# A change to a kernel

A Trainium2 kernel in raw Bass. Each change is traced through the code before it is run; then its result is given, and at the end why.

## The inputs

From the reference program:

~~~python
D_MODEL = 1024
BATCH = 1
SEQ = 128
DEPTH = 2
DEC_BATCH = 1
DEC_SEQ = 512
PAST_LEN = 128
GRID_W = 64
N_EVEN = (DEPTH + 1) // 2
N_ODD = DEPTH // 2
EPS = 1e-6
Q_BLOCK = 128
ROPE_BASE = 10000.0
B_HEADS = 8
B_KV_HEADS = 2
B_HEAD_DIM = 64
A_HEADS = 4
A_QK_DIM = 64
A_V_DIM = 128
A_CHUNK = 64
EVEN_IN = B_HEADS * B_HEAD_DIM + 2 * B_KV_HEADS * B_HEAD_DIM + A_HEADS * (2 * A_QK_DIM + 2 * A_V_DIM) + 4 * A_HEADS
EVEN_MIX = B_HEADS * B_HEAD_DIM + A_HEADS * A_V_DIM
C_HEADS = 8
C_Q_LORA = 384
C_KV_LORA = 256
C_NOPE = 64
C_ROPE = 32
C_V = 64
D_RNN = 512
RG_BLOCKS = 8
RG_BW = D_RNN // RG_BLOCKS
RG_C = 8.0
CONV_W = 4
CONV_LEFT = 2
ODD_IN = C_Q_LORA + C_KV_LORA + C_ROPE + 2 * D_RNN
ODD_MIX = C_HEADS * C_V + D_RNN
N_EXPERTS = 16
EXPERT_FF = 512
EC_CAPACITY = 2
kernel_name = 'hybrid_diffusion_prefix_step'
~~~

The reference program's inputs, by name, type and shape:

~~~text
x_prompt: float32 [1, 128, 1024]
x_sample: float32 [1, 512, 1024]
state_mlstm_C: float32 [1, 1, 2, 4, 64, 128]
state_mlstm_n: float32 [1, 1, 2, 4, 64]
state_mlstm_m: float32 [1, 1, 2, 4]
cache_gqa_k: float32 [1, 1, 128, 2, 64]
cache_gqa_v: float32 [1, 1, 128, 2, 64]
cache_mla_ckv: float32 [1, 1, 128, 256]
cache_mla_krope: float32 [1, 1, 128, 32]
state_rglru_h: float32 [1, 1, 2, 512]
c: float32 [1, 1024]
c_ctx: float32 [1024]
norm1_w: float32 [2, 1024]
norm2_w: float32 [2, 1024]
final_norm_w: float32 [1024]
ada_w: float32 [2, 1024, 6144]
ada_b: float32 [2, 6144]
ev_w_in: float32 [1, 1024, 2320]
ev_w_out: float32 [1, 1024, 1024]
gqa_q_norm: float32 [1, 64]
gqa_k_norm: float32 [1, 64]
mlstm_gate_b: float32 [1, 16]
mlstm_norm_w: float32 [1, 512]
od_w_in: float32 [1, 1024, 1696]
od_w_out: float32 [1, 1024, 1024]
mla_q_norm: float32 [1, 384]
mla_kv_norm: float32 [1, 256]
mla_w_uq: float32 [1, 384, 768]
mla_w_ukv: float32 [1, 256, 1024]
rg_conv_w: float32 [1, 4, 512]
rg_conv_b: float32 [1, 512]
rg_wa: float32 [1, 2, 8, 64, 64]
rg_ba: float32 [1, 2, 512]
rg_wx: float32 [1, 2, 8, 64, 64]
rg_bx: float32 [1, 2, 512]
rg_lambda: float32 [1, 2, 512]
router_w: float32 [2, 1024, 16]
exp_w_gate: float32 [2, 16, 1024, 512]
exp_w_up: float32 [2, 16, 1024, 512]
exp_w_down: float32 [2, 16, 512, 1024]
~~~

## The kernel

This version passes the check below. Parts that the changes do not touch are left out, as marked.

~~~python
import itertools
import math
from contextlib import ExitStack
import concourse.bass as bass
from concourse import mybir
F32 = mybir.dt.float32
F32R = mybir.dt.float32r
U32 = mybir.dt.uint32
I32 = mybir.dt.int32
BF16 = mybir.dt.bfloat16
ALU = mybir.AluOpType
ACT = mybir.ActivationFunctionType
AX = mybir.AxisListType
P = 128
D = 1024
KD = D // P
NS, NP = 512, 128
NT = NS + NP
TILES = NT // P
ST = NS // P
PT = ST
# ... lines 22 to 37 left out
NE, FF = 16, 512
CAPS, CAPP = NS * 2 // NE, NP * 2 // NE
CAP = CAPS + CAPP
# ... lines 41 to 50 left out
    def link(self, ins):
        self(ins)
        self.wait()
class Carve:
    def __init__(self, ap, at=0):
        self.ap, self.at = ap, at
# ... lines 57 to 68 left out
def build(nc, A, O):
    ctx = ExitStack()
    with ctx:
        place = {}
        def sb(name, shape, dt=F32):
# ... lines 74 to 94 left out
        xr = sb("xr", [P, TILES, D])
        proj = sb("proj", [P, TILES, PROJ_W])
        ident = sb("ident", [P, P])
        small = sb("small", [P, 640])
        hold = sb("hold", [P, 2, D])
        psum = ctx.enter_context(nc.psum_tensor("psum", [P, 8, 512], F32))
        def bank(n, w=512):
            return psum[:, n, 0:w]
        def keep_busy(pe, n, b):
            for _ in range(n):
                pe.matmul(bank(b, P), ident[:, :], ident[:, :], start=True, stop=True)
# ... lines 106 to 118 left out
        xm = sb("xm", [P, 2, D])
# ... lines 120 to 164 left out
        one = R4(1)
# ... lines 166 to 198 left out
        def values_of(t, lo=0, n=AH):
            return proj[:, t, C_VA + 129 * lo:C_VA + 129 * (lo + n)].rearrange("p (h e) -> p h e", e=AV + 1)
        def front():
# ... lines 202 to 214 left out
            ROWS = 5 * KD
            MODT = (7, 0, 1, 6)
            ssq, rstd = small[:, 0:TILES], small[:, 8:8 + TILES]
# ... lines 218 to 262 left out
            with nc.Block("front") as block:
# ... lines 264 to 332 left out
                def _(pe):
# ... lines 334 to 378 left out
                    def gate(step):
# ... lines 380 to 445 left out
                def _(act):
# ... lines 447 to 476 left out
                    def gate(step):
# ... lines 478 to 499 left out
                    for what, n in plan:
# ... lines 501 to 507 left out
                        elif what == "apply":
# ... lines 509 to 513 left out
                            for k in range(4, KD):
                                ins = act.activation(xm[:, n % 2, k * P:(k + 1) * P], bank(5 + 2 * (n % 2))[:, (k - 4) * P:(k - 3) * P], ACT.Identity,
                                                     scale=modcol[:, 1, k, c:c + 1], bias=modcol[:, 0, k, c:c + 1])
# ... lines 517 to 537 left out
                def _(dve):
                    own = Steps(dve, s["own"])
# ... lines 540 to 561 left out
                    def weights_low(i):
                        raw, high, low = weights[i][0:3]
                        for k in range(0, KD, 2):
                            dve.wait_ge(s["whigh"], 4 * i + k // 2 + 1)
                            dve.tensor_tensor(low[:, k:k + 2, :], raw[:, k:k + 2, :], high[:, k:k + 2, :], ALU.subtract).then_inc(s["wlow"], 1)
# ... lines 567 to 580 left out
                            dve.tensor_scalar(proj[:, t, C_KA:C_KA + 256], src[:, 0:256], AQ ** -0.5, None, ALU.mult).then_inc(s["half"], 1)
                            ins = dve.tensor_copy(values_of(t, 0, 2)[:, :, 0:AV], src[:, 256:512].rearrange("p (h e) -> p h e", e=AV))
                        ins.then_inc(s["dve"], 1)
                    def gate(step):
# ... lines 585 to 616 left out
                            dve.sem_inc(s["S"], 1)
# ... lines 618 to 714 left out
                            dve.sem_inc(s["rows"], 1)
# ... lines 716 to 737 left out
        def mlstm():
# ... lines 739 to 742 left out
            E = s2(2, 2, 4, P)
# ... lines 744 to 756 left out
            sums = steps[:-2] + [(0, ST), (1, ST)]
# ... lines 758 to 763 left out
            with nc.Block("mlstm") as block:
# ... lines 765 to 878 left out
                def _(act):
                    def exponent(i, d):
                        t = order[i]
                        act.wait_ge(s["mask"], 2 * i + d + 1)
                        if i >= 2:
                            act.wait_ge(s["out"], 2 * (i - 2) + d + 1)
                        for n in range(4):
                            r, j = n // 2, n % 2
                            ex = act.activation(E[:, i % 2, d, n, :], psum[:, 2 + d, n * P:(n + 1) * P], ACT.Exp, bias=col(0, d, t, 2 * j + r))
                        ex.then_inc(s["E"], 1)
# ... lines 889 to 925 left out
                def _(dve):
                    own = Steps(dve, s["own"])
# ... lines 928 to 989 left out
                    last = TILES - 1
# ... lines 991 to 1021 left out
        def attention(name, heads, scale, q_of, k_of, v_of, slots, tmp, extra=None, short=0):
            s = {n: sem(f"{name}_{n}") for n in ("s", "max", "p", "sum", "n", "na", "t", "c0", "c1", "o", "out", "own", "halves")}
            extra = extra or {}
            NB = 5
            four = tmp(4, NT)
            Pb = [four[:, n, :] for n in range(4)] + [xm[:, 1, 0:NT]]
            mx, nb, rsum, rr = (small[:, 300 + 8 * i:300 + 8 * i + NB] for i in range(4))
# ... lines 1029 to 1032 left out
            HALF = NT // 2
# ... lines 1034 to 1038 left out
            def rows(u):
# ... lines 1040 to 1050 left out
            with nc.Block(name) as block:
# ... lines 1052 to 1105 left out
                def _(dve):
                    if "vector" in extra:
                        extra["vector"](dve)
                    own = Steps(dve, s["own"])
                    def take(pair):
# ... lines 1111 to 1144 left out
                def _(act):
                    if "scalar" in extra:
                        extra["scalar"](act)
                    for i in range(N + NB - 1):
# ... lines 1149 to 1161 left out
                        if 1 <= i <= N and by_act(i - 1):
                            u = i - 1
                            act.wait_ge(s["sum"], u + 1)
                            act.activation(Pb[u % NB], Pb[u % NB], ACT.Copy, scale=rr[:, u % NB:u % NB + 1]).then_inc(s["na"], 1)
# ... lines 1166 to 1184 left out
        idx = sb("idx", [CAP, NE], I32)
        gate = sb("gate", [CAP, NE])
# ... lines 1187 to 1190 left out
        def out_splits(l, s):
# ... lines 1192 to 1195 left out
            def vector_end(dve):
                for n, k in enumerate(SPLIT_FIRST[l]):
                    dve.wait_ge(s["high"], n + 1)
                    dve.tensor_tensor(wv_low[:, k, :], wv[:, k, :], wv_high[:, k, :], ALU.subtract).then_inc(s["low"], 1)
            return {"scalar_end": scalar_end, "vector_end": vector_end}
        def out_loads(l, w_out, s):
            def issue(sp, scored):
                sp.dma_start(wv, w_out.rearrange("(k p) n -> p k n", p=P)).then_inc(s["w"], 16)
                if l == 0:
                    for cond in range(2):
                        sp.dma_start(hold[:, cond, :], mod_rows[l, cond:cond + 1, 2 * D:3 * D].to_broadcast([P, D])).then_inc(s["gm"], 16)
                for t in range(TILES):
                    if l == 0:
                        sp.wait_ge(scored, TILES * (((t + 1) * D - 1) // NT + 1))
# ... lines 1210 to 1213 left out
                    sp.dma_start(xr[:, t, :], src).then_inc(s["x"], 16)
                if l:
                    for cond in range(2):
                        sp.dma_start(hold[:, cond, :], mod_rows[l, cond:cond + 1, 2 * D:3 * D].to_broadcast([P, D])).then_inc(s["gm"], 16)
# ... lines 1218 to 1224 left out
        NSLOT, NHIGH, HW = 8, 6, 2048
        SLOT_AT = (4, 5, 2, 3, 0, 1, 6, 7)
        span_of = {n: place[n] for n in ("ring", "xT", "xr")}
        assert span_of["xT"] == span_of["ring"] + 4 * 6 * 4096 and span_of["xr"] == span_of["xT"] + 4 * KD * NT
        wraw = [nc.alloc_sbuf_tensor_at(f"wraw{i}", [P, 4096], F32, offset=place["ring"] + 4 * 4096 * SLOT_AT[i]) for i in range(NSLOT)]
        wlow = [nc.alloc_sbuf_tensor_at(f"wlow{i}", [P, 4096], F32R, offset=place["ring"] + 4 * 4096 * SLOT_AT[i]) for i in range(NSLOT)]
        def load_weights(sp, l, m, ready):
            n, e = EXPERT_ORDER[m]
            src = A[EXPERT_W[n]][l, e].rearrange("(p k) n -> p (k n)", p=P)
            sp.dma_start(wraw[m % NSLOT][:, :], src).then_inc(ready[m % NSLOT], 16)
        def expert_semaphores(l):
            return [sem(f"x{l}_w{i}") for i in range(NSLOT)]
        def out_and_route(l, early, ready):
            s = {n: sem(f"o{l}_{n}") for n in ("mods", "mm", "gx", "x", "sq", "root", "own", "xm", "turned", "copied",
                                              "lg", "mx", "ex", "pt", "pown", "recip", "aff", "affT", "top", "it", "st", "row0", "row1", "stp", "rowp",
                                              "whigh", "wlow", "xhigh", "xlow", "mrow", "rwm", "shifted")}
            cs = Carve(projf)
            mods, nw = cs(2, 2, D), cs(D)
            junk = cs(D)
# ... lines 1244 to 1261 stand in the diff
                @block.sync
                def _(sp):
                    for j in range(2):
                        for cond in range(2):
                            at = KD * (2 * j + cond)
                            sp.dma_start(mrows[at:at + KD, :], mod_rows[l, cond, (4 - j) * D:(5 - j) * D].rearrange("(k p) -> k p", p=P)).then_inc(s["mrow"], 16)
                    sp.dma_start(mrows[4 * KD:5 * KD, :], A["norm2_w"][l].rearrange("(k p) -> k p", p=P)).then_inc(s["mrow"], 16)
                    for cond in range(2):
                        for j in range(2):
                            sp.dma_start(mods[:, cond, j, :], mod_rows[l, cond:cond + 1, (3 + j) * D:(4 + j) * D].to_broadcast([P, D])).then_inc(s["mods"], 16)
                    sp.dma_start(nw, A["norm2_w"][l:l + 1, :].to_broadcast([P, D])).then_inc(s["mods"], 16)
                    with nc.allow_non_contiguous_dma(reason="64-byte rows"):
                        sp.dma_start(rw, A["router_w"][l].rearrange("(k p) e -> p k e", p=P)).then_inc(s["mods"], 16)
# ... lines 1275 to 1280 left out
                    sp.dma_start(shift_v.rearrange("p c e -> p (c e)"), shift_rows[l:l + 1].rearrange("a c e -> a (c e)").to_broadcast([P, 2 * NE])).then_inc(s["mrow"], 16)
                    for t in range(ST):
                        sp.wait_ge(s["x"], 2 * (t + 1))
                        sp.dma_start(x_rows[t * P:(t + 1) * P, :], xr[:, t, :]).then_inc(s["st"], 16)
# ... lines 1285 to 1291 stand in the diff
                    sp.wait_ge(s["row1"], 16 * 2)
                    sp.wait_ge(s["stp"], 16)
                    sp.wait_ge(s["rowp"], 16)
                @block.tensor
                def _(pe):
                    def product(t, h, lo=0, hi=KD):
                        u = 2 * t + h
                        if lo == 0 and u >= 4:
                            pe.wait_ge(s["gx"], u - 3)
                        if lo == 0 and h == 0:
                            pe.wait_ge(s["xlow"], t + 1)
                        for at in range(lo, hi):
# ... lines 1304 to 1315 left out
                    def turn(t):
                        pe.wait_ge(s["x"], 2 * (t + 1))
                        for h in range(2):
                            if t >= 1:
                                pe.wait_ge(s["copied"], 2 * (t - 1) + h + 1)
                            for k in range(4):
                                mm = pe.transpose(bank(4 + h)[:, k * P:(k + 1) * P], xr[:, t, (4 * h + k) * P:(4 * h + k + 1) * P], ident[:, :])
                            mm.then_inc(s["turned"], 1)
                    def logits(t):
                        pe.wait_ge(s["copied"], 2 * t + 2)
                        dst = lg[0][:, t * NE:(t + 1) * NE] if t < ST else lg[1]
                        for k in range(KD):
                            mm = pe.matmul(dst, xT[:, k, t * P:(t + 1) * P], rwm[:, t // ST, k, :], start=(k == 0), stop=(k == KD - 1))
                        mm.then_inc(s["lg"], 1)
                    def turn_modulation():
                        pe.wait_ge(s["mrow"], 16 * 5)
                        pe.transpose(bank(6)[:, 0:5 * KD], mrows[0:5 * KD, :], ident[0:5 * KD, 0:5 * KD]).then_inc(s["shifted"], 1)
                    def shift_logits():
                        pe.wait_ge(s["rwm"], 1)
                        shift = mcol[:, 2 * KD:4 * KD].rearrange("p (c k) -> p c k", c=2)
                        for k in range(KD):
                            mm = pe.matmul(bank(6)[0:NE, 64:66], rw[:, k, :], shift[:, :, k], start=(k == 0), stop=(k == KD - 1))
# ... lines 1338 to 1350 stand in the diff
                        if t == 1:
                            shift_logits()
                        if t:
                            logits(t - 1)
                    product(PT, 0, 0, 3)
                    turn(ST - 1)
                    product(PT, 0, 3, 6)
                    logits(ST - 1)
                    product(PT, 0, 6, KD)
# ... lines 1360 to 1374 stand in the diff
                    def residual(t, h):
                        u = 2 * t + h
                        dve.wait_ge(s["mm"], u + 1)
                        dve.tensor_tensor(g, bank(u % 4), hold[:, t // ST, h * 512:(h + 1) * 512], ALU.mult).then_inc(s["gx"], 1)
                        dve.wait_ge(s["gx"], u + 1)
                        dve.tensor_tensor(xr[:, t, h * 512:(h + 1) * 512], xr[:, t, h * 512:(h + 1) * 512], g, ALU.add).then_inc(s["x"], 1)
                        dve.wait_ge(s["x"], u + 1)
                    def norm(t):
                        dve.wait_ge(s["root"], t + 1)
                        own.link(dve.reciprocal(rstd[:, t:t + 1], rstd[:, t:t + 1]))
                        if t >= 2:
                            dve.wait_ge(s[f"row{t % 2}"], 16 * (t // 2))
                        own.link(dve.scalar_tensor_tensor(out=xm[:, t % 2, :], in0=xr[:, t, :], scalar=rstd[:, t:t + 1], in1=mods[:, t // ST, 1, :],
# ... lines 1388 to 1425 stand in the diff
                        dve.tensor_tensor(wv_low[:, k, :], wv[:, k, :], wv_high[:, k, :], ALU.subtract).then_inc(s["wlow"], 1)
                    rows_low(1)
                    dve.wait_ge(early["gm"], 32)
                    dve.wait_ge(early["x"], 16 * TILES)
                    for t in range(ST):
                        residual(t, 0)
                        if 1 <= t < PT:
                            rows_low(t + 1)
                        residual(t, 1)
                        if t == 0:
                            dve.wait_ge(s["mods"], 16 * 6)
                            for cond in range(2):
                                own(dve.scalar_tensor_tensor(out=mods[:, cond, 1, :], in0=mods[:, cond, 1, :], scalar=1.0, in1=nw, op0=ALU.add, op1=ALU.mult))
                            dve.wait_ge(s["shifted"], 1)
                            own.link(dve.tensor_copy(mcol, bank(6)[:, 0:5 * KD]))
                            for cond in range(2):
                                m8 = mcol[:, KD * cond:KD * (cond + 1)]
                                own.link(dve.scalar_tensor_tensor(out=m8, in0=m8, scalar=1.0, in1=mcol[:, 4 * KD:5 * KD], op0=ALU.add, op1=ALU.mult))
                                ins = dve.tensor_tensor(rwm[:, cond], rw, m8.unsqueeze(2).to_broadcast([P, KD, NE]), ALU.mult)
                            ins.then_inc(s["rwm"], 1)
                        norm(t)
                        if t == 1:
                            dve.wait_ge(s["shifted"], 2)
                            dve.tensor_copy(shift_t[0:NE, :], bank(6)[0:NE, 64:66]).then_inc(s["rwm"], 1)
# ... lines 1450 to 1488 stand in the diff
                    def root(t):
                        act.wait_ge(s["x"], 2 * (t + 1))
                        act.activation(junk, xr[:, t, :], ACT.Square, accum_out=ssq[:, t:t + 1]).then_inc(s["sq"], 1)
                        act.wait_ge(s["sq"], t + 1)
                        act.activation(rstd[:, t:t + 1], ssq[:, t:t + 1], ACT.Sqrt, scale=1.0 / D, bias=EPS).then_inc(s["root"], 1)
                    def turn_copy(t):
                        for h in range(2):
                            act.wait_ge(s["turned"], 2 * t + h + 1)
                            if h == 0:
                                act.wait_ge(s["mm"], 2 * t + 2)
# ... lines 1499 to 1505 stand in the diff
                        act.activation(xh[:, t % 2], xT[:, :, t * P:(t + 1) * P], ACT.Copy).then_inc(s["xhigh"], 1)
                    rows_high(0)
                    for k in split_later:
                        act.activation(wv_high[:, k, :], wv[:, k, :], ACT.Copy).then_inc(s["whigh"], 1)
                    rows_high(1)
                    for t in range(TILES):
                        if 1 <= t < PT:
                            rows_high(t + 1)
                        if t:
                            turn_copy(t - 1)
# ... lines 1516 to 1535 stand in the diff
        pick_last, y_high, y_low = ring_r[:, 5120:5760], ring_r[:, 6408:7432], ring_r[:, 2560:3584]
        def last_result(pe, t, b):
            for h in range(2):
                part = slice(h * 512, (h + 1) * 512)
                pe.matmul(bank(b + h), pick_last[0:CAP, t * P:(t + 1) * P], y_high[0:CAP, part], start=True, stop=False)
                mm = pe.matmul(bank(b + h), pick_last[0:CAP, t * P:(t + 1) * P], y_low[0:CAP, part], start=False, stop=True)
            return mm
        def experts(l, ready, following, x_in):
            s = {n: sem(f"x{l}_{n}") for n in ("g2", "gat0", "gat1", "xT", "xH", "xL", "hs", "hid", "hT", "hH", "hL",
                                              "ys", "ye", "sc", "high", "low", "half", "mm", "ids", "idf", "lasthigh", "last")}
            M = len(EXPERT_ORDER)
            cs = Carve(projf)
            g2 = cs(D)
            xg = cs(2, D)
            hid = cs(FF)
            cr = Carve(proj_r, cs.at)
            xgT = cr(2, KD, CAP)
            high = [cr(HW) for _ in range(2)]
            high += [hold_r, xm_r, xr_r[:, TILES * D - HW:]]
# ... lines 1555 to 1559 left out
            def raw_of(m, h):
                return wraw[m % NSLOT][:, h * HW:(h + 1) * HW]
            def low_of(m, h):
                return wlow[m % NSLOT][:, h * HW:(h + 1) * HW]
            with nc.Block(f"experts_{l}") as block:
                @block.sync
# ... lines 1566 to 1572 stand in the diff
                    if following:
                        following["sync_first"](sp)
                    for m in range(NSLOT, M):
                        sp.wait_ge(s["mm"], m - NSLOT + 1)
# ... lines 1577 to 1580 left out
                    sp.dma_start(ids[0:CAP, :], A["token_ids"].to_broadcast([CAP, NT])).then_inc(s["ids"], 16)
                    sp.wait_ge(s["mm"], M)
                    sp.wait_ge(s["sc"], 16 * (NE - 1))
                    for t in range(TILES):
                        sp.dma_start(xr[:, t, :], x_rows[t * P:(t + 1) * P, :]).then_inc(x_in[t], 16)
                @block.gpsimd
                def _(pool):
                    def gather(e):
                        if e >= 2:
                            pool.wait_ge(s["xT"], 2 * (e - 1))
                        pool.indirect_dma_start(xg[0:CAP, e % 2, :], None, xm_rows,
                                                bass.IndirectOffsetOnAxis(ap=idx[:, e:e + 1], axis=0)).then_inc(s[f"gat{e % 2}"], 16)
                    def scatter(e):
                        pool.wait_ge(s["ys"], 2 * (e + 1))
                        if e == 0:
                            pool.wait_ge(s["g2"], 32)
                        pool.tensor_tensor(ye[0:CAP, :], ye[0:CAP, :], g2[0:CAP, :], ALU.mult).then_inc(s["ye"], 1)
# ... lines 1598 to 1609 left out
                def _(pe):
# ... lines 1611 to 1623 left out
                    def into_hidden(e, n):
# ... lines 1625 to 1631 left out
                        for h in range(2):
# ... lines 1633 to 1635 left out
                            if h == 0:
                                mm.then_inc(s["half"], 1)
# ... lines 1638 to 1645 left out
                    def down(e):
# ... lines 1647 to 1650 left out
                        for h in range(2):
# ... lines 1652 to 1655 left out
                            if h == 0:
                                mm.then_inc(s["half"], 1)
# ... lines 1658 to 1675 left out
                def _(act):
                    def weights_high(m):
                        act.wait_ge(ready[m % NSLOT], 16 * (m // NSLOT + 1))
                        for h in range(2):
                            if m >= 3:
                                act.wait_ge(s["mm"] if h else s["half"], m - 2)
                            act.activation(high_of(m, h), raw_of(m, h), ACT.Copy).then_inc(s["high"], 1)
                    def turn_high(e):
                        if e:
                            act.wait_ge(s["mm"], PLACE_OF[1, e - 1] + 1)
                        for h in range(2):
                            act.wait_ge(s["xT"], 2 * e + h + 1)
                            act.activation(xgT[:, 0, 4 * h:4 * h + 4, :], bank(h)[:, 0:4 * CAP].rearrange("p (k c) -> p k c", k=4), ACT.Copy).then_inc(s["xH"], 1)
                    def gate_hidden(e):
# ... lines 1690 to 1692 left out
                        act.activation(hid[0:CAP, :], bank(2)[0:CAP, :], ACT.Silu).then_inc(s["hs"], 1)
                    def hidden_high(e):
# ... lines 1695 to 1697 left out
                        act.activation(hidT[:, 0], bank(6)[:, 0:FB * CAP].rearrange("p (k c) -> p k c", k=FB), ACT.Copy).then_inc(s["hH"], 1)
                    def weigh(e):
# ... lines 1700 to 1702 left out
                        for c in range(2):
                            act.activation(ye[0:CAP, c * 512:(c + 1) * 512], bank(4 + c)[0:CAP, :], ACT.Copy, scale=gate[:, e:e + 1]).then_inc(s["ys"], 1)
# ... lines 1705 to 1723 left out
                        following["scalar_last"](act, s["mm"])
                    for c in range(2):
                        part = slice(c * 512, (c + 1) * 512)
                        act.wait_ge(s["last"], c + 1)
# ... lines 1728 to 1735 stand in the diff
                        for h in range(2):
                            dve.wait_ge(s["xH"], 2 * e + h + 1)
                            dve.tensor_tensor(xgT[:, 1, 4 * h:4 * h + 4, :], bank(h)[:, 0:4 * CAP].rearrange("p (k c) -> p k c", k=4),
                                              xgT[:, 0, 4 * h:4 * h + 4, :], ALU.subtract).then_inc(s["xL"], 1)
                    def hidden_low(e):
                        dve.wait_ge(s["hH"], e + 1)
                        dve.tensor_tensor(hidT[:, 1], bank(6)[:, 0:FB * CAP].rearrange("p (k c) -> p k c", k=FB), hidT[:, 0], ALU.subtract).then_inc(s["hL"], 1)
                    def hidden(e):
# ... lines 1744 to 1751 stand in the diff
                            weights_low(PLACE_OF[2, e - 1])
                            hidden_low(e - 1)
                        if e + 1 < NE:
                            weights_low(PLACE_OF[0, e + 1])
                        hidden(e)
                        if e + 1 < NE:
                            turn_low(e + 1)
                            weights_low(PLACE_OF[1, e + 1])
                    weights_low(PLACE_OF[2, NE - 1])
                    hidden_low(NE - 1)
                    dve.tensor_copy(idf[0:CAP, :], idx[:, NE - 1:NE]).then_inc(s["idf"], 1)
                    dve.wait_ge(s["ids"], 16)
                    dve.wait_ge(s["idf"], 1)
                    dve.tensor_scalar(pick_last[0:CAP, :], ids[0:CAP, :], idf[0:CAP, :], None, ALU.is_equal)
# ... lines 1766 to 1768 left out
                    dve.wait_ge(s["g2"], 32)
                    for c in range(2):
                        part = slice(c * 512, (c + 1) * 512)
                        dve.scalar_tensor_tensor(out=y_last[0:CAP, part], in0=bank(4 + c)[0:CAP, :], scalar=gate[:, NE - 1:NE], in1=g2[0:CAP, part],
                                                 op0=ALU.mult, op1=ALU.mult).then_inc(s["last"], 1)
# ... lines 1774 to 1803 left out
        v2 = [ringf[:, 8192 + 512 * n:8704 + 512 * n] for n in range(TILES)] + [xmf[:, 512:1024]]
# ... lines 1805 to 1810 left out
        ROWS = [("rg_conv_w", 16), ("rg_conv_b", 4), ("rg_ba", 8), ("rg_bx", 8), ("rg_lambda", 8), ("state_rglru_h", 8)]
# ... lines 1812 to 1836 left out
        def odd_ahead():
            s = {n: sem("n1a_" + n) for n in ("rows", "turnrows", "par", "own", "whigh", "w0", "w1", "w2")}
            def sync_first(sp):
                for cond in range(2):
                    sp.dma_start(prow[2 * KD * cond:2 * KD * (cond + 1), :], mod_rows[1, cond, 0:2 * D].rearrange("(k p) -> k p", p=P)).then_inc(s["rows"], 16)
                sp.dma_start(prow[4 * KD:5 * KD, :], A["norm1_w"][1].rearrange("(k p) -> k p", p=P)).then_inc(s["rows"], 16)
# ... lines 1843 to 1860 left out
            def vector_before(dve):
                own = Steps(dve, s["own"])
# ... lines 1863 to 1865 left out
                for c in range(2):
                    scale = par[:, 2 * KD * c + KD:2 * KD * (c + 1)]
                    own(dve.scalar_tensor_tensor(out=scale, in0=scale, scalar=1.0, in1=par[:, 4 * KD:5 * KD], op0=ALU.add, op1=ALU.mult))
                raw, highs, lo = odd_w[1][0:3]
# ... lines 1870 to 1874 left out
        def odd_front(x_in):
# ... lines 1876 to 1879 left out
            ssq, rstd = small[:, 0:TILES], small[:, 8:8 + TILES]
# ... lines 1881 to 1889 left out
            XSPANS = ((0, 3 * P), (3 * P, 2 * P))
# ... lines 1891 to 1928 left out
            with nc.Block("odd_front") as block:
# ... lines 1930 to 1962 left out
                def _(pe):
# ... lines 1964 to 1973 left out
                    def unit(n):
# ... lines 1975 to 1977 left out
                        if what[0] == "x":
                            lo, width = XSPANS[span]
# ... lines 1980 to 2047 left out
                    def keys_values(n):
# ... lines 2049 to 2055 left out
                        for k in range(2):
                            if n < 8:
                                j, c = n // 2, n % 2
                                lo, w = (0, 512) if c == 0 else (512, 256)
# ... lines 2060 to 2094 left out
                def _(act):
# ... lines 2096 to 2112 left out
                    def evict(n):
# ... lines 2114 to 2117 left out
                        lo, width = XSPANS[span]
# ... lines 2119 to 2162 left out
                    def keys_values(n):
                        act.wait_ge(s["kvmm"], n + 1)
                        b = n % 4
                        if n < 8:
                            j, c = n // 2, n % 2
                            lo, w = (0, 512) if c == 0 else (512, 256)
# ... lines 2169 to 2174 left out
                    for what, n in plan:
# ... lines 2176 to 2185 left out
                        elif what == "apply":
# ... lines 2187 to 2190 left out
                            for k in range(4, KD):
                                ins = act.activation(xm[:, n % 2, k * P:(k + 1) * P], bank(5 + 2 * (n % 2))[:, (k - 4) * P:(k - 3) * P], ACT.Identity,
                                                     scale=par[:, c + KD + k:c + KD + k + 1], bias=par[:, c + k:c + k + 1])
# ... lines 2194 to 2251 left out
                def _(dve):
                    own = Steps(dve, s["own"])
# ... lines 2254 to 2264 left out
                    def weights_low(i, lo=0, hi=4):
                        raw, highs, low = odd_w[i][0:3]
                        for n, ((a, b), high) in list(enumerate(highs))[lo:hi]:
                            if i >= 2:
                                dve.wait_ge(s["whigh"], SPLIT_AT[i] - 4 + n + 1)
                            dve.tensor_tensor(low[:, a:b, :], raw[:, a:b, :], high, ALU.subtract).then_inc(s["wlow"], 1)
                    def soft():
# ... lines 2272 to 2341 left out
                            dve.tensor_tensor(xr[:, n, :], xr[:, n, :], psum[:, SEL_BANK[n]:SEL_BANK[n] + 2, :].rearrange("p a n -> p (a n)"), ALU.add).then_inc(s["add"], 1)
# ... lines 2343 to 2400 left out
        def final_norm(x_in):
            s = {n: sem("f_" + n) for n in ("w", "sel", "add", "sq", "root", "recip", "y", "out")}
            cs = Carve(projf)
            nw, junk = cs(D), cs(D)
            ssq, rstd = small[:, 0:TILES], small[:, 8:8 + TILES]
# ... lines 2406 to 2433 left out
                        dve.tensor_tensor(xr[:, t, :], xr[:, t, :], psum[:, SEL_BANK[t]:SEL_BANK[t] + 2, :].rearrange("p a n -> p (a n)"), ALU.add).then_inc(s["add"], 1)
# ... lines 2435 to 2526 left out
~~~

## The check

Each version is built for the chip and then run in the instruction-level simulator with its race detector on. The run must end, and the outputs must be finite and agree with the reference within bounds. A version can fail by a data race, a semaphore race, a deadlock, NaN or inf, wrong values, a read of memory that it has not written, or a refusal by the build. The simulator fills memory that was never written with NaN and refuses most reads of bytes that still belong to an earlier tile.

## Change 1, to the kernel above

~~~diff
--- before.py
+++ after.py
@@ -1244,18 +1244,20 @@
             rw = cs(KD, NE)
             g = cs(512)
             g2 = cs(2, 512)
-            affT = cs(NT)
-            vals, idxf = cs(CAP), cs(CAP)
+            HALF, B0 = NS // 2, 32
+            affT, affP = cs(HALF), cs(P)
+            vals, idxf, back = cs(CAP), cs(CAP), cs(2, CAPS)
             iu = cs(CAP).bitcast(U32)
-            soft = cs(TILES, NE)
+            soft_all, soft_p = cs(2, 2 * B0), cs(1, NE)
+            soft_s = soft_all.rearrange("p j (h x) -> p j h x", h=2)[:, :, :, 0:NE]
+            merged = cs(4, NE)
             mrows, mcol = cs(P), cs(5 * KD)
             rwm, shift_t, shift_v = cs(2, KD, NE), cs(2), cs(2, NE)
             xh = Carve(proj_r, cs.at)(2, KD, P)
             table = small[:, 40:44]
             ssq, rstd, mxs, sums = small[:, 0:5], small[:, 8:13], small[:, 16:21], small[:, 24:29]
             lg = (bank(7)[:, 0:ST * NE], bank(2)[:, 0:NE])
-            affb = (psum[0:NE, 6, :], psum[0:NE, 3, 0:P])
-            trunk = (slice(0, ST), slice(PT, TILES))
+            affb = (psum[0:B0 + NE, 6, 0:HALF], psum[0:NE, 3, 0:P])
             split_later = [k for k in range(KD) if k not in SPLIT_FIRST[l]]
             K_ORDER = list(SPLIT_FIRST[l]) + split_later
             with nc.Block(f"out_{l}") as block:
@@ -1285,7 +1287,7 @@
                         sp.wait_ge(s["xm"], t + 1)
                         sp.dma_start(xm_rows[t * P:(t + 1) * P, :], xm[:, t % 2, :]).then_inc(s[f"row{t % 2}"], 16)
                     sp.wait_ge(s["mm"], 2 * TILES)
-                    for m in range(2, 6):
+                    for m in range(2, 4):
                         load_weights(sp, l, m, ready)
                     sp.wait_ge(s["st"], 16 * ST)
                     sp.wait_ge(s["row0"], 16 * 2)
@@ -1338,13 +1340,17 @@
                         mm.then_inc(s["shifted"], 1)
                     def turn_affinities(c):
                         pe.wait_ge(s["aff"], c + 1)
-                        for t in range(trunk[c].start, trunk[c].stop):
-                            mm = pe.transpose(affb[c][:, (t % ST) * P:(t % ST + 1) * P], soft[:, t, :], ident[:, :])
+                        if c == 0:
+                            for j in range(2):
+                                mm = pe.transpose(affb[0][:, j * P:(j + 1) * P], soft_all[:, j, 0:B0 + NE], ident[:, :])
+                        else:
+                            mm = pe.transpose(affb[1], soft_p[:, 0, :], ident[:, :])
                         mm.then_inc(s["affT"], 1)
                     keep_busy(pe, 6, 7)
-                    turn_modulation()
                     for t in range(ST):
                         product(t, 0)
+                        if t == 0:
+                            turn_modulation()
                         if t:
                             turn(t - 1)
                         product(t, 1)
@@ -1360,15 +1366,23 @@
                     product(PT, 1, 0, 1)
                     turn_affinities(0)
                     product(PT, 1, 1, KD)
-                    keep_busy(pe, 7, 3)
+                    keep_busy(pe, 5, 3)
                     turn(PT)
                     logits(PT)
-                    keep_busy(pe, 9, 3)
+                    keep_busy(pe, 10, 3)
                     turn_affinities(1)
-                    keep_busy(pe, 6, 2)
+                    keep_busy(pe, 5, 7)
                     pe.wait_ge(s["top"], 1)
-                    pe.transpose(bank(4)[0:CAP, 0:NE], idxf[0:NE, :], ident[0:NE, 0:NE])
-                    pe.transpose(bank(4)[0:CAP, NE:2 * NE], vals[0:NE, :], ident[0:NE, 0:NE]).then_inc(s["it"], 1)
+                    for n, a in enumerate((idxf[0:NE, 0:CAPS], vals[0:NE, 0:CAPS])):
+                        mm = pe.transpose(bank(4)[0:CAPS, n * NE:(n + 1) * NE], a, ident[0:NE, 0:NE])
+                    mm.then_inc(s["it"], 1)
+                    for n in range(2):
+                        mm = pe.transpose(bank(5)[0:CAPS, n * NE:(n + 1) * NE], back[B0:B0 + NE, n, :], ident[B0:B0 + NE, B0:B0 + NE])
+                    mm.then_inc(s["it"], 1)
+                    keep_busy(pe, 7, 7)
+                    pe.wait_ge(s["top"], 2)
+                    pe.transpose(bank(0)[0:CAP, 0:NE], idxf[0:NE, :], ident[0:NE, 0:NE])
+                    pe.transpose(bank(0)[0:CAP, NE:2 * NE], vals[0:NE, :], ident[0:NE, 0:NE]).then_inc(s["it"], 1)
                 @block.vector
                 def _(dve):
                     own = Steps(dve, s["own"])
@@ -1388,38 +1402,63 @@
                                                           op0=ALU.mult, op1=ALU.mult))
                         dve.tensor_tensor(xm[:, t % 2, :], xm[:, t % 2, :], mods[:, t // ST, 0, :], ALU.add).then_inc(s["xm"], 1)
                         dve.wait_ge(s["xm"], t + 1)
+                    trunk = ((soft_s, lg[0].rearrange("p (h j e) -> p j h e", h=2, j=2), (2, 2),
+                              rstd[:, 0:ST].rearrange("p (h j) -> p j h", h=2), mxs[:, 0:ST].rearrange("p (h j) -> p j h", h=2), sums[:, 0:ST].rearrange("p (h j) -> p j h", h=2),
+                              shift_v[:, 0:1, :].unsqueeze(1).to_broadcast([P, 2, 2, NE])),
+                             (soft_p, lg[1].rearrange("p (t e) -> p t e", e=NE), (1,),
+                              rstd[:, PT:TILES], mxs[:, PT:TILES], sums[:, PT:TILES], shift_v[:, 1:2, :]))
                     def softmax_start(c):
-                        q, v = trunk[c], lg[c].rearrange("p (t e) -> p t e", e=NE)
-                        dve.wait_ge(s["lg"], q.stop)
+                        soft, v, shape, scale, top, _, shift = trunk[c]
+                        full = [P, *shape, NE]
+                        dve.wait_ge(s["lg"], (ST, TILES)[c])
                         if c == 0:
                             dve.wait_ge(s["mrow"], 16 * 7)
-                        own.link(dve.tensor_tensor(soft[:, q], v, rstd[:, q].unsqueeze(2).to_broadcast([P, q.stop - q.start, NE]), ALU.mult))
-                        own.link(dve.tensor_tensor(soft[:, q], soft[:, q], shift_v[:, c:c + 1, :].to_broadcast([P, q.stop - q.start, NE]), ALU.add))
-                        own.link(dve.tensor_reduce(mxs[:, q], soft[:, q], AX.X, ALU.max))
-                        dve.tensor_tensor(soft[:, q], soft[:, q], mxs[:, q].unsqueeze(2).to_broadcast([P, q.stop - q.start, NE]), ALU.subtract).then_inc(s["mx"], 1)
+                        own.link(dve.tensor_tensor(soft, v, scale.unsqueeze(1 + len(shape)).to_broadcast(full), ALU.mult))
+                        own.link(dve.tensor_tensor(soft, soft, shift, ALU.add))
+                        own.link(dve.tensor_reduce(top, soft, AX.X, ALU.max))
+                        dve.tensor_tensor(soft, soft, top.unsqueeze(1 + len(shape)).to_broadcast(full), ALU.subtract).then_inc(s["mx"], 1)
                     def softmax_end(c):
-                        q = trunk[c]
+                        soft, _, shape, _, _, total, _ = trunk[c]
                         dve.wait_ge(s["ex"], c + 1)
-                        own.link(dve.tensor_reduce(sums[:, q], soft[:, q], AX.X, ALU.add))
-                        own.link(dve.reciprocal(sums[:, q], sums[:, q]))
-                        dve.tensor_tensor(soft[:, q], soft[:, q], sums[:, q].unsqueeze(2).to_broadcast([P, q.stop - q.start, NE]), ALU.mult).then_inc(s["aff"], 1)
-                    LO, AT, ROUNDS = (0, NS), (0, CAPS), (CAPS // 8, CAPP // 8)
+                        own.link(dve.tensor_reduce(total, soft, AX.X, ALU.add))
+                        own.link(dve.reciprocal(total, total))
+                        dve.tensor_tensor(soft, soft, total.unsqueeze(1 + len(shape)).to_broadcast([P, *shape, NE]), ALU.mult).then_inc(s["aff"], 1)
+                    ROWS, AT, ROUNDS = (B0 + NE, NE), (0, CAPS), (CAPS // 8, CAPP // 8)
+                    aff = (affT[0:B0 + NE, :], affP[0:NE, :])
                     def take_affinities(c):
                         dve.wait_ge(s["affT"], c + 1)
-                        own.link(dve.tensor_copy(affT[0:NE, LO[c]:(LO + (NT,))[c + 1]], affb[c]))
+                        own.link(dve.tensor_copy(aff[c], affb[c]))
                     def choose(c, lo, hi):
-                        a = affT[0:NE, LO[c]:(LO + (NT,))[c + 1]]
+                        a, rows = aff[c], ROWS[c]
                         for r in range(lo, hi):
                             at = AT[c] + 8 * r
-                            v8 = vals[0:NE, at:at + 8]
+                            v8 = vals[0:rows, at:at + 8]
                             own.link(dve.max(v8, a))
-                            own.link(dve.max_index(iu[0:NE, at:at + 8], v8, a))
+                            own.link(dve.max_index(iu[0:rows, at:at + 8], v8, a))
                             if r + 1 < ROUNDS[c]:
                                 own.link(dve.match_replace(a, v8, a, -1.0))
+                    def offer_main():
+                        second = slice(B0, B0 + NE)
+                        own(dve.tensor_copy(idxf[0:NE, 0:CAPS], iu[0:NE, 0:CAPS]))
+                        own(dve.tensor_scalar(back[second, 0, :], iu[second, CAPS - 1::-1], float(HALF), None, ALU.add))
+                        own.link(dve.tensor_copy(back[second, 1, :], vals[second, CAPS - 1::-1]))
+                        dve.sem_inc(s["top"], 1)
+                    def merge():
+                        dve.wait_ge(s["it"], 2)
+                        first, v_first, second, v_second = [bank(4 + n // 2)[0:CAPS, n % 2 * NE:(n % 2 + 1) * NE] for n in range(4)]
+                        i_second, v2, take, d = [merged[0:CAPS, n, :] for n in range(4)]
+                        own(dve.tensor_copy(i_second, second))
+                        own.link(dve.tensor_copy(v2, v_second))
+                        own(dve.tensor_tensor(take, v_first, v2, ALU.is_ge))
+                        own(dve.tensor_tensor(gate[0:CAPS, :], v_first, v2, ALU.max))
+                        own.link(dve.tensor_tensor(d, first, i_second, ALU.subtract))
+                        own.link(dve.tensor_tensor(d, d, take, ALU.mult))
+                        own(dve.tensor_tensor(idx[0:CAPS, :], d, i_second, ALU.add))
                     def rows_low(t):
                         dve.wait_ge(s["xhigh"], t + 1)
                         dve.tensor_tensor(xT_r.rearrange("p (k n) -> p k n", k=KD)[:, :, t * P:(t + 1) * P], xT[:, :, t * P:(t + 1) * P], xh[:, t % 2],
                                           ALU.subtract).then_inc(s["xlow"], 1)
+                    own(dve.memset(soft_all, 0.0))
                     rows_low(0)
                     for n, k in enumerate(split_later):
                         dve.wait_ge(s["whigh"], n + 1)
@@ -1450,39 +1489,45 @@
                     softmax_start(0)
                     softmax_end(0)
                     take_affinities(0)
-                    choose(0, 0, 6)
+                    choose(0, 0, 3)
+                    dve.wait_ge(s["mm"], 2 * TILES)
+                    last = slice(512, D)
+                    own.link(dve.tensor_tensor(g, bank((2 * TILES - 1) % 4), hold[:, 1, last], ALU.mult))
+                    dve.tensor_tensor(xr[:, PT, last], xr[:, PT, last], g, ALU.add).then_inc(s["x"], 1)
+                    choose(0, 3, 6)
                     dve.wait_ge(s["root"], PT + 1)
                     dve.reciprocal(rstd[:, PT:TILES], rstd[:, PT:TILES]).then_inc(s["recip"], 1)
                     dve.wait_ge(s["recip"], 1)
+                    softmax_start(1)
                     choose(0, 6, 7)
-                    softmax_start(1)
+                    softmax_end(1)
                     choose(0, 7, ROUNDS[0])
-                    softmax_end(1)
+                    offer_main()
                     take_affinities(1)
                     choose(1, 0, ROUNDS[1])
-                    own.link(dve.tensor_copy(idxf[0:NE, :], iu[0:NE, :]))
-                    own.link(dve.tensor_scalar(idxf[0:NE, CAPS:CAP], idxf[0:NE, CAPS:CAP], float(NS), None, ALU.add))
+                    own.link(dve.tensor_scalar(idxf[0:NE, CAPS:CAP], iu[0:NE, CAPS:CAP], float(NS), None, ALU.add))
                     dve.sem_inc(s["top"], 1)
-                    dve.wait_ge(s["it"], 1)
-                    own(dve.tensor_copy(idx[:, :], bank(4)[0:CAP, 0:NE]))
-                    own(dve.tensor_copy(gate[:, :], bank(4)[0:CAP, NE:2 * NE]))
+                    merge()
+                    dve.wait_ge(s["it"], 3)
+                    own(dve.tensor_copy(idx[CAPS:CAP, :], bank(0)[CAPS:CAP, 0:NE]))
+                    own(dve.tensor_copy(gate[CAPS:CAP, :], bank(0)[CAPS:CAP, NE:2 * NE]))
                 @block.gpsimd
                 def _(pool):
                     own = Steps(pool, s["pown"])
                     pool.wait_ge(early["gm"], 32)
                     pool.wait_ge(early["x"], 16 * TILES)
                     pool.wait_ge(s["mods"], 16 * 6)
-                    for h in range(2):
-                        half = slice(h * 512, (h + 1) * 512)
-                        pool.wait_ge(s["pt"], h + 1)
-                        own.link(pool.tensor_tensor(g2[:, h, :], g2[:, h, :], hold[:, 1, half], ALU.mult))
-                        own.link(pool.tensor_tensor(xr[:, PT, half], xr[:, PT, half], g2[:, h, :], ALU.add))
-                        pool.sem_inc(s["x"], 1)
-                        if h == 0:
-                            pool.wait_ge(s["xm"], ST)
-                            pool.wait_ge(s[f"row{PT % 2}"], 16 * (PT // 2))
-                        own(pool.tensor_tensor(xm[:, PT % 2, half], xr[:, PT, half], mods[:, 1, 1, half], ALU.mult))
-                    pool.wait_ge(s["pt"], 3)
+                    lo, hi = slice(0, 512), slice(512, D)
+                    pool.wait_ge(s["pt"], 1)
+                    own.link(pool.tensor_tensor(g2[:, 0, :], g2[:, 0, :], hold[:, 1, lo], ALU.mult))
+                    own.link(pool.tensor_tensor(xr[:, PT, lo], xr[:, PT, lo], g2[:, 0, :], ALU.add))
+                    pool.sem_inc(s["x"], 1)
+                    pool.wait_ge(s["xm"], ST)
+                    pool.wait_ge(s[f"row{PT % 2}"], 16 * (PT // 2))
+                    own(pool.tensor_tensor(xm[:, PT % 2, lo], xr[:, PT, lo], mods[:, 1, 1, lo], ALU.mult))
+                    pool.wait_ge(s["x"], 2 * TILES)
+                    own(pool.tensor_tensor(xm[:, PT % 2, hi], xr[:, PT, hi], mods[:, 1, 1, hi], ALU.mult))
+                    pool.wait_ge(s["pt"], 2)
                     pool.tensor_tensor(xm[:, PT % 2, :], xm[:, PT % 2, :], mods[:, 1, 0, :], ALU.add).then_inc(s["xm"], 1)
                 @block.scalar
                 def _(act):
@@ -1499,7 +1544,7 @@
                             act.activation(xT[:, 4 * h:4 * h + 4, t * P:(t + 1) * P], bank(4 + h).rearrange("p (k c) -> p k c", k=4), ACT.Copy).then_inc(s["copied"], 1)
                     def exponent(c):
                         act.wait_ge(s["mx"], c + 1)
-                        act.activation(soft[:, trunk[c]], soft[:, trunk[c]], ACT.Exp).then_inc(s["ex"], 1)
+                        act.activation((soft_s, soft_p)[c], (soft_s, soft_p)[c], ACT.Exp).then_inc(s["ex"], 1)
                     def rows_high(t):
                         if t >= 2:
                             act.wait_ge(s["mm"], 2 * (t - 1))
@@ -1516,20 +1561,18 @@
                         if t < PT:
                             root(t)
                     act.activation(table[:, 0:1], ident[:, 0:1], ACT.Exp)
-                    for h in range(2):
-                        act.wait_ge(s["mm"], 2 * PT + h + 1)
-                        act.activation(g2[:, h, :], bank((2 * PT + h) % 4), ACT.Copy).then_inc(s["pt"], 1)
-                        if h == 0:
-                            exponent(0)
-                            act.activation(table[:, 1:2], ident[:, 0:1], ACT.Sqrt)
+                    act.wait_ge(s["mm"], 2 * PT + 1)
+                    act.activation(g2[:, 0, :], bank((2 * PT) % 4), ACT.Copy).then_inc(s["pt"], 1)
+                    exponent(0)
+                    act.activation(table[:, 1:2], ident[:, 0:1], ACT.Sqrt)
+                    turn_copy(PT)
                     root(PT)
                     act.dma_start(x_rows[PT * P:(PT + 1) * P, :], xr[:, PT, :]).then_inc(s["stp"], 16)
-                    turn_copy(PT)
                     act.activation(table[:, 2:3], ident[:, 0:1], ACT.Exp)
-                    act.wait_ge(s["pown"], 6)
+                    exponent(1)
+                    act.wait_ge(s["pown"], 4)
                     act.wait_ge(s["recip"], 1)
                     act.activation(xm[:, PT % 2, :], xm[:, PT % 2, :], ACT.Copy, scale=rstd[:, PT:TILES]).then_inc(s["pt"], 1)
-                    exponent(1)
                     act.wait_ge(s["xm"], TILES)
                     act.dma_start(xm_rows[PT * P:(PT + 1) * P, :], xm[:, PT % 2, :]).then_inc(s["rowp"], 16)
         y_last, ids, idf = ringf[:, 4096:5120], ringf[:, 5760:6400], ringf[:, 6400:6401]
@@ -1566,7 +1609,7 @@
                 def _(sp):
                     for n in range(2):
                         sp.wait_ge(s[f"gat{n}"], 16)
-                    for m in range(6, NSLOT):
+                    for m in range(4, NSLOT):
                         load_weights(sp, l, m, ready)
                     for cond, lo, hi in ((0, 0, CAPS), (1, CAPS, CAP)):
                         sp.dma_start(g2[lo:hi, :], mod_rows[l, cond:cond + 1, 5 * D:6 * D].to_broadcast([hi - lo, D])).then_inc(s["g2"], 16)
@@ -1728,8 +1771,8 @@
                         act.activation(y_high[0:CAP, part], y_last[0:CAP, part], ACT.Copy).then_inc(s["lasthigh"], 1)
                 @block.vector
                 def _(dve):
-                    def weights_low(m):
-                        for h in range(2):
+                    def weights_low(m, lo=0, hi=2):
+                        for h in range(lo, hi):
                             dve.wait_ge(s["high"], 2 * m + h + 1)
                             dve.tensor_tensor(low_of(m, h), raw_of(m, h), high_of(m, h), ALU.subtract).then_inc(s["low"], 1)
                     def turn_low(e):
@@ -1744,8 +1787,9 @@
                         dve.wait_ge(s["hs"], e + 1)
                         dve.wait_ge(s["mm"], PLACE_OF[1, e] + 1)
                         dve.tensor_tensor(hid[0:CAP, :], hid[0:CAP, :], bank(3)[0:CAP, :], ALU.mult).then_inc(s["hid"], 1)
-                    weights_low(0)
+                    weights_low(0, 0, 1)
                     turn_low(0)
+                    weights_low(0, 1, 2)
                     weights_low(1)
                     for e in range(NE):
                         if e:
~~~

### Trace

1. The hunks in order.
- 1244: `affT` shrinks to 256 columns; new `affP`, `back`, `soft_all` [P,2,64], `soft_p`, `soft_s`, `merged`; `affb[0]` becomes bank 6, partitions 0:48, columns 0:256.
- 1285 and 1566: weight loads 4 and 5 move from `out_l` to `experts_l`.
- 1338: two 48-column transposes into bank 6; `turn_modulation()` moves after `product(0, 0)`.
- 1360: `keep_busy` counts change, one moves from bank 2 to bank 7; transposes into banks 4, 5, 0; `top` waits 1 and 2; `it` counts to 3.
- 1388: `trunk` views, top-k on 48 rows, `offer_main`, `merge`, memset of `soft_all`.
- 1450: DVE takes the second half of the prompt residual (bank 1, `g`, `xr`, `x`); Pool waits change.
- 1499 and 1516: `exponent` views; ACT order changes; `pt` counts 2, `pown` wait 4.
- 1728 and 1744: `weights_low(0)` is split around `turn_low(0)`.

2. Constants: ST=4, PT=4, TILES=5, CAPS=64, CAPP=16, CAP=80, HALF=256, ROUNDS=(8,2).

3. Layout. Tile t = 2h+j lands in `soft_all[:, j, 32h:32h+16]`. Transpose j puts it on partitions 32h+e, column 128j+p, so the token is 256h + column. `offer_main` adds `float(HALF)` to rows 32:48, which matches. Columns 16:32 are written by `memset(soft_all, 0.0)`. Later `own.link` waits on DVE cover the memset before `aff` is raised. Rows 16:32 of `affT` hold zeros, and their top-k results are never read.

4. Merge arithmetic. The first list descends and `CAPS - 1::-1` reverses the second. The elementwise max of the two gives the top 64 of the union. The index is `(first - i_second) * take + i_second`, which picks the matching side. Each `tensor_tensor` has at most one PSUM input, because `second` and `v_second` are first copied to `merged`.

5. Semaphore `x`. DVE raises it to 8 over tiles 0–3. Pool adds 1 after its linked add on `lo`. DVE adds 1 on the `last` add. Can the two arrive in either order? Pool needs `pt` 1, which needs `mm` 9; DVE needs `mm` 10. They are unordered. The printed waiters above 8 are `turn(PT)`, `root(PT)` and the Pool wait, all at 10. `residual` waits at most for 8, and `mm` 9 follows in PE order `turn(ST - 1)`, which waited for `x` ≥ 8. No printed wait asks for 9, so the order does not matter.

6. DVE read of `bank((2*TILES-1) % 4)` = bank 1 follows `wait_ge(s["mm"], 10)`. No later PE write to bank 1 is printed in the block. `g` was last read by `residual(3, 1)`, which ended on `wait_ge(s["x"], 8)`. `rstd[:, PT]` is read after `root` 5 and `recip` 1.

7. Pool counts. The `own` calls are link, link, own, own, giving `pown` = 4, as ACT waits. `pt` is 1 after the `g2` copy and 2 after the scaling of `xm`, and Pool waits for 2. `xr[:, PT, hi]` is read after `x` ≥ 10.

8. Cycle check. `turn(PT)` needs `x` 10. The DVE add needs `affT` 1 and `mm` 10, both raised earlier in PE order. ACT runs `turn_copy(PT)`, `root(PT)`, then `exponent(1)`, which needs `mx` 2. DVE raises that after `root` 5 and `lg` 5, and `lg` 5 needs `copied` 10 from `turn_copy(PT)`. ACT's scaling needs `pown` 4, which needs `x` 10. No cycle forms. `turn_modulation` still precedes the DVE wait on `shifted` 1, and `product(1, 0)` (u=2) has no `gx` wait.

9. `keep_busy(pe, 5, 7)` writes bank 7 columns 0:128, over `lg[0]`. DVE read `lg[0]` in `softmax_start(0)`, before raising `aff` 1. PE has by then waited for `aff` 2 in `turn_affinities(1)`, which closes it. `keep_busy(pe, 10, 3)` completes ahead of the bank 3 transpose, since the Trainium skill, page "PSUM — Partial Sum Buffer", states that matmuls complete in program order.

10. Banks 4 and 5. The transposes follow `top` 1. ACT's last read was `turn_copy(PT)`, covered by the wait for `copied` 10 in `logits(PT)`. `merge` reads after `it` 2. The bank 0 transposes follow `top` 2; the last read of bank 0 was ACT's `g2` copy, which raised `pt` 1, ahead of Pool's `x` increment that `turn(PT)` waited for. DVE reads bank 0 after `it` 3. PE writes bank 0 while DVE reads banks 4 and 5, which are different banks.

11. `sem_inc(s["top"], 1)` in `offer_main` is a sequencer instruction, but it follows `own.link`, which waits for all three writes. Is `vals` shared unsafely? PE reads `vals[0:16, 0:64]` after `top` 1 while `choose(1, ...)` writes columns 64:80. These are disjoint. The final transpose reads `idxf[0:16, 0:80]`, written by `offer_main` (0:64) and by the linked `tensor_scalar` (64:80), all before `top` 2.

12. `turn_copy(PT)` now comes before `root(PT)`. It waits for `turned` and `mm` 10 itself. The store of `xr[:, PT]` still follows `root(PT)` with `x` ≥ 10. Removing the second `g2` copy drops only ACT's `mm` 10 wait, which `turn_copy(PT)` repeats.

13. New operands. The transpose of `back[32:48, n, :]` with `ident[32:48, 32:48]` has both operands starting at partition 32, a legal row position, with output at partition 0. Is it a row-tile collision? The Trainium skill, page "PSUM — Partial Sum Buffer", forbids different row tiles writing one bank at once. Row tile 0 writes bank 4, row tile 32 writes bank 5, and `keep_busy` goes to bank 7, so they are kept apart. Bank 5 was last written by `turn(PT)`, long completed. The last copies start at partition 64, a quadrant start. On the reversed uint32 read, the Trainium skill, page "VectorE: DVE Perf Modes", names steps of ±1 as supported. `idx` is I32 in SBUF, written from exact small floats.

14. `merge` writes `idx[0:64]` and `gate[0:64]`; the final copies write rows 64:80. Together they cover all 80 rows. In `merge`, `d` is read after links, and `take` is covered by the link on the `d` subtract.

15. Weight loads. Slots 4 and 5 map through `SLOT_AT` to ring offsets 0 and 1. `weights_high(m)` waits `ready[m % 8]` ≥ 16 for m = 4, 5, still raised once on the first round. A later load only delays the writes, now past the block boundary. The writes of `following["sync_first"]` are left out in part. `turn_low(0)` needs `xH`, which needs the PE turn of the gathered rows, and PE's waits on `low` in the expert block are left out. The `low` counts keep their order 1, 2, 3, 4.

16. Space: `affT` shrinks by 384 columns, the additions come to about 400, so the net growth is small.

17. No certain fault was found. The riskiest new accesses are the two unordered increments of `x`, closed by every waiter above 8 asking for 10, and the partition-32 transpose into bank 5, closed by `wait_ge(s["it"], 2)` and its separate bank. The remaining risks are a build refusal of the reversed or four-dimensional operands and a tie in top-k. The forecast is a pass.

Verdict before the run: it passes the check (chance of passing: 72 in 100).

### Result

The version passed the check. It also gave the right result on a Trainium2 chip.

## Why change 1 passed

A near version failed with a data race:

~~~text
PsumBankConflict: PSUM bank conflict (core 0): PE WRITE(psum) and the earlier PE WRITE(psum) both use PSUM bank 4, partitions 0-31, and nothing orders them: the earlier instruction is PE instruction #1897 and engine PE is only synchronized with PE instructions through #1880. PSUM collision: two Tensor Engine matmuls from different row tiles (stationary operands at SBUF partitions 0 and 32, tiling mode 32x128) write the same PSUM bank quadrant (partitions 0-63 and 0-63) without ordering. The PE array runs different row tiles of one tiling mode concurrently; on trn2 this is NRT error 1004 (PSUM_COLLISION) at 4 or more fp32 columns per matmul and silently wrong sums at 1-2 columns.
[cut]
~~~

From that version to this one:

~~~diff
--- before.py
+++ after.py
@@ -1374,11 +1374,14 @@
                     keep_busy(pe, 5, 7)
                     pe.wait_ge(s["top"], 1)
-                    for n, (a, lo) in enumerate(((idxf[0:NE, 0:CAPS], 0), (back[B0:B0 + NE, 0, :], B0), (vals[0:NE, 0:CAPS], 0), (back[B0:B0 + NE, 1, :], B0))):
-                        mm = pe.transpose(bank(4)[0:CAPS, n * NE:(n + 1) * NE], a, ident[lo:lo + NE, lo:lo + NE])
+                    for n, a in enumerate((idxf[0:NE, 0:CAPS], vals[0:NE, 0:CAPS])):
+                        mm = pe.transpose(bank(4)[0:CAPS, n * NE:(n + 1) * NE], a, ident[0:NE, 0:NE])
+                    mm.then_inc(s["it"], 1)
+                    for n in range(2):
+                        mm = pe.transpose(bank(5)[0:CAPS, n * NE:(n + 1) * NE], back[B0:B0 + NE, n, :], ident[B0:B0 + NE, B0:B0 + NE])
                     mm.then_inc(s["it"], 1)
                     keep_busy(pe, 7, 7)
                     pe.wait_ge(s["top"], 2)
-                    pe.transpose(bank(5)[0:CAP, 0:NE], idxf[0:NE, :], ident[0:NE, 0:NE])
-                    pe.transpose(bank(5)[0:CAP, NE:2 * NE], vals[0:NE, :], ident[0:NE, 0:NE]).then_inc(s["it"], 1)
+                    pe.transpose(bank(0)[0:CAP, 0:NE], idxf[0:NE, :], ident[0:NE, 0:NE])
+                    pe.transpose(bank(0)[0:CAP, NE:2 * NE], vals[0:NE, :], ident[0:NE, 0:NE]).then_inc(s["it"], 1)
                 @block.vector
                 def _(dve):
@@ -1442,6 +1445,6 @@
                         dve.sem_inc(s["top"], 1)
                     def merge():
-                        dve.wait_ge(s["it"], 1)
-                        first, second, v_first, v_second = [bank(4)[0:CAPS, n * NE:(n + 1) * NE] for n in range(4)]
+                        dve.wait_ge(s["it"], 2)
+                        first, v_first, second, v_second = [bank(4 + n // 2)[0:CAPS, n % 2 * NE:(n % 2 + 1) * NE] for n in range(4)]
                         i_second, v2, take, d = [merged[0:CAPS, n, :] for n in range(4)]
                         own(dve.tensor_copy(i_second, second))
@@ -1506,7 +1509,7 @@
                     dve.sem_inc(s["top"], 1)
                     merge()
-                    dve.wait_ge(s["it"], 2)
-                    own(dve.tensor_copy(idx[CAPS:CAP, :], bank(5)[CAPS:CAP, 0:NE]))
-                    own(dve.tensor_copy(gate[CAPS:CAP, :], bank(5)[CAPS:CAP, NE:2 * NE]))
+                    dve.wait_ge(s["it"], 3)
+                    own(dve.tensor_copy(idx[CAPS:CAP, :], bank(0)[CAPS:CAP, 0:NE]))
+                    own(dve.tensor_copy(gate[CAPS:CAP, :], bank(0)[CAPS:CAP, NE:2 * NE]))
                 @block.gpsimd
                 def _(pool):
~~~

The weakest place was the two pairs of candidate transposes before `merge`. The change puts the second half's top-k on partitions 32:48, so `back[B0:B0 + NE, n, :]` with `ident[B0:B0 + NE, B0:B0 + NE]` runs on row tile 32, while `idxf` and `vals` run on row tile 0. The Trainium skill, page "PSUM — Partial Sum Buffer", states the deciding rule: different row tiles may not write one bank at the same time, and software must order them. PE program order does not do it.

The near version alternated both row tiles into `bank(4)` with no wait between them. Its message reports two PE writes to bank 4 from operands at partitions 0 and 32, each covering output partitions 0-63. That fits those transposes, which write `CAPS` = 64 rows; the earlier one is #1897, and PE is synchronized only through #1880. Message and page agree: error 1004 at 4 or more columns, and each transpose writes 16.

This version writes row tile 32 into `bank(5)[0:CAPS, n * NE:(n + 1) * NE]` and keeps `bank(4)` for row tile 0. The last row-tile-0 transposes move to `bank(0)`, away from bank 5, which `merge` reads. The added `then_inc` makes `it` count 3, so `merge` waits for 2 and the final copies for 3. The chip run also gave the right result.

The trace in hindsight. The forecast was right. Step 13 decided it: it named the row-tile rule and showed row tile 0 on bank 4 and row tile 32 on bank 5, the split the near version lacked. Step 10 closed the move to bank 0. No step that bears on the result is false. Step 16 is loose: the additions come to 464 columns (128 + 128 + 128 + 16 + 64), the old `soft` frees 80 and `affT` frees 384, so the net growth is zero. Step 15 rested on left-out lines (part of `following["sync_first"]` and the PE waits on `low`). Step 13's support for the reversed uint32 read came from a rule about 16-bit perf modes, so that point was a guess. The result settles it: the build accepted the reversed and four-dimensional operands, and no top-k tie broke these inputs. Ties on other inputs: not run.

To carry over. When a change moves a small PE transpose or matmul to operands at another start partition (here 32), list the PSUM bank of each neighbouring PE write. Where row tiles of one tiling mode would write the same bank quadrant, give each its own bank, or put a wait or an explicit drain between them, since PE order does not separate row tiles of one tiling mode.
